# A change to a kernel

A Trainium2 kernel in raw Bass for eight cores. Each change is traced through the code before it is run; then its result is given, and at the end why.

## The inputs

From the reference program:

~~~python
D_MODEL = 2048
BATCH = 8
SEQ = 2048
DEPTH = 1
D_ATT = D_MODEL // 2
ATT_HEAD_DIM = 128
N_ATT_HEADS = D_ATT // ATT_HEAD_DIM
Q_BLOCK = 128
D_SSD = D_MODEL
SSD_HEAD_DIM = 64
N_SSD_HEADS = D_SSD // SSD_HEAD_DIM
SSD_GROUPS = 8
D_STATE = 128
CONV_K = 4
CHUNK = 128
D_XBC = D_SSD + 2 * SSD_GROUPS * D_STATE
D_MIX = D_ATT + D_SSD
PROJ_SIZES = (D_ATT, D_ATT, D_ATT, N_ATT_HEADS, D_ATT, D_SSD, D_XBC, N_SSD_HEADS)
D_PROJ = sum(PROJ_SIZES)
NORM_EPS = 1e-5
kernel_name = "fox_ssd_parallel_heads_deepnorm"
def setup_inputs(seed: int = 0) -> dict:
    key = jax.random.key(seed)
    ks = jax.random.split(key, 12)
    beta = (8.0 * DEPTH) ** -0.25
    x = jax.random.normal(ks[0], (BATCH, SEQ, D_MODEL), jnp.float32)
    w_in = jax.random.normal(ks[1], (DEPTH, D_MODEL, D_PROJ), jnp.float32) * D_MODEL ** -0.5
    b_forget = 2.0 + 0.5 * jax.random.normal(ks[2], (DEPTH, N_ATT_HEADS), jnp.float32)
    conv_w = jax.random.normal(ks[3], (DEPTH, CONV_K, D_XBC), jnp.float32) * CONV_K ** -0.5
    conv_b = 0.02 * jax.random.normal(ks[4], (DEPTH, D_XBC), jnp.float32)
    dt0 = jnp.exp(jax.random.uniform(ks[5], (DEPTH, N_SSD_HEADS), jnp.float32,
                                     math.log(1e-3), math.log(1e-1)))
    dt_bias = dt0 + jnp.log(-jnp.expm1(-dt0))
    a_log = jnp.log(jax.random.uniform(ks[6], (DEPTH, N_SSD_HEADS), jnp.float32, 1.0, 16.0))
    d_skip = 1.0 + 0.1 * jax.random.normal(ks[7], (DEPTH, N_SSD_HEADS), jnp.float32)
    ssd_norm_w = 1.0 + 0.1 * jax.random.normal(ks[8], (DEPTH, D_SSD), jnp.float32)
    w_out = jax.random.normal(ks[9], (DEPTH, D_MIX, D_MODEL), jnp.float32) * (D_MIX ** -0.5) * beta
    ln_g = 1.0 + 0.1 * jax.random.normal(ks[10], (DEPTH, D_MODEL), jnp.float32)
    ln_b = 0.02 * jax.random.normal(ks[11], (DEPTH, D_MODEL), jnp.float32)
    return {"x": x, "w_in": w_in, "b_forget": b_forget, "conv_w": conv_w, "conv_b": conv_b,
            "dt_bias": dt_bias, "a_log": a_log, "d_skip": d_skip, "ssd_norm_w": ssd_norm_w,
            "w_out": w_out, "ln_g": ln_g, "ln_b": ln_b}
~~~

## The kernel

This version passes the check below. Parts that the changes do not touch are left out, as marked.

~~~python
import math
import numpy as np
import ml_dtypes
import concourse.bass as bass
import concourse.mybir as mybir
from concourse.bass_utils import run_bass_kernel_spmd
F32 = mybir.dt.float32
BF16 = mybir.dt.bfloat16
I32 = mybir.dt.int32
AF = mybir.ActivationFunctionType
ALU = mybir.AluOpType
L = 2048
D = 2048
# ... lines 14 to 20 left out
class Buf:
    __slots__ = ("name", "w", "r", "excl")
    def __init__(self, name, excl=False):
        self.name = name
        self.w = None
        self.r = {}
        self.excl = excl
class Prog:
# ... lines 29 to 36 left out
    def _sem(self, key):
        if key not in self.cnt:
            self.cnt[key] = 0
            self.sem_order.append(key)
# ... lines 41 to 75 left out
    def op(self, eng, fn, reads=(), writes=(), signal=True):
# ... lines 77 to 89 left out
        self.ops[eng].append((waits, fn, (eng, 1) if signal else None))
        return tok
    def dma(self, eng, pairs, key, reads=(), writes=(), **kw):
# ... lines 93 to 95 left out
        for i, (o, a) in enumerate(pairs):
            def fn(e, o=o, a=a):
                return e.dma_start(out=o, in_=a, **kw)
            self.ops[eng].append((waits if i == 0 else {}, fn, (key, 16)))
# ... lines 100 to 105 left out
    def wait_all(self, eng, toks):
# ... lines 107 to 112 left out
        self.ops[eng].append((waits, None, None))
# ... lines 114 to 117 left out
    def emit(self):
        nc = self.nc
        from contextlib import ExitStack
# ... lines 121 to 141 left out
def inherit(news, olds):
    for n in news:
        for o in olds:
            for k, v in list(o.r.items()) + ([o.w] if o.w else []):
                if n.r.get(k, 0) < v:
                    n.r[k] = v
class Mem:
# ... lines 149 to 157 left out
    def alloc(self, shape, dtype, name="t"):
        esz = 2 if dtype == BF16 else 4
        nbytes = int(np.prod(shape[1:])) * esz
        off = (self.cur + 31) // 32 * 32
        self.offs[name] = off
        assert off + nbytes <= self.top, "SBUF overflow %s need %d at %d top %d" % (name, nbytes, off, self.top)
        self.cur = off + nbytes
        self.peak = max(self.peak, self.cur)
        self.n += 1
        return self.nc.alloc_sbuf_tensor_at("%s_%s%d" % (name, self.tag, self.n), list(shape), dtype, offset=off)
# ... lines 168 to 172 left out
def slab_plan():
# ... lines 174 to 180 left out
    plan.append(("fd", fd))
    for hp in range(4):
        plan.append(("vz%d" % hp, list(range(V0 + hp * 256, V0 + (hp + 1) * 256))
                     + list(range(ZA0 + hp * 256, ZA0 + (hp + 1) * 256))))
        for h in (2 * hp, 2 * hp + 1):
            plan.append(("qk%d" % h, list(range(Q0 + h * 128, Q0 + (h + 1) * 128))
                         + list(range(K0 + h * 128, K0 + (h + 1) * 128))))
    for g in range(8):
        plan.append(("z%d" % g, list(range(ZS0 + g * 256, ZS0 + (g + 1) * 256))))
        plan.append(("xs%d" % g, list(range(XBC0 + g * 256, XBC0 + (g + 1) * 256))))
        plan.append(("bc%d" % g, list(range(XBC0 + 2048 + g * 128, XBC0 + 2048 + (g + 1) * 128))
                     + list(range(XBC0 + 3072 + g * 128, XBC0 + 3072 + (g + 1) * 128))))
    offs = {}
    o = 0
    for name, cols in plan:
        offs[name] = (o, len(cols))
        o += 16 * len(cols)
# ... lines 198 to 204 stand in the diff
    for n, w in CP_FIELDS:
        offs[n] = (o, w)
        o += w
    return offs, o
def make_wpack(w_in):
    plan, offs, tot = slab_plan()
    wp = np.zeros((128, tot), np.float32)
    for name, cols in plan:
        o, W = offs[name]
        blk = np.zeros((D, W), np.float32)
        idx = np.array(cols)
        ok = idx >= 0
        blk[:, ok] = w_in[:, idx[ok]]
        wp[:, o:o + 16 * W] = blk.reshape(16, 128, W).transpose(1, 0, 2).reshape(128, 16 * W)
    return wp
def make_cpack(b_forget, conv_w, conv_b, dt_bias, a_log, d_skip, ssd_norm_w, ln_g, ln_b):
    offs, tot = cp_layout()
    cp = np.zeros((128, tot), np.float32)
    def put(name, arr):
        o, w = offs[name]
        cp[:, o:o + w] = arr
    put("ident", np.eye(128, dtype=np.float32))
    s = np.arange(128)[:, None]
    l = np.arange(128)[None, :]
    maskT = np.where(l >= s, 0.0, NEG).astype(np.float32)
    put("mask4", np.tile(maskT, (1, 4)))
    put("ones", np.ones((128, 512), np.float32))
    s127 = np.zeros((128, 128), np.float32)
    s127[127] = 1.0
    put("sel127", s127)
    selA = np.zeros((128, 8, 128), np.float32)
# ... lines 236 to 238 left out
    put("selAneg", selA.reshape(128, -1))
    pr = np.zeros((128, 3), np.float32)
# ... lines 241 to 246 left out
    put("prm3", pr)
    put("dskip", np.tile(d_skip[None, :], (128, 1)))
    put("normw", np.tile(ssd_norm_w[None, :], (128, 1)))
    put("lng", np.tile(ln_g[None, :], (128, 1)))
    put("lnb", np.tile(ln_b[None, :], (128, 1)))
    cbg = np.zeros((128, 512), np.float32)
# ... lines 253 to 264 stand in the diff
                           3072 + np.arange(g * 128, (g + 1) * 128)])
def make_convdg(conv_w):
    dgs = np.zeros((8, 128, 3, 4, 128), np.float32)
    r = np.arange(128)
    for g in range(8):
        wg = conv_w[:, group_channels(g)].reshape(4, 4, 128)
        for j in range(3):
            for k in range(4):
                dgs[g, r, j, k, r] = wg[k, j]
    return dgs.reshape(8, 128, 1536)
def build_program(dbg=False, phases=3):
# ... lines 276 to 278 left out
    x_tok = nc.dram_tensor("x_tok", [L, D], F32, kind="ExternalInput").ap()
    xT = nc.dram_tensor("xT", [D, L], F32, kind="ExternalInput").ap()
    wpack = nc.dram_tensor("wpack", [128, wtot], F32, kind="ExternalInput").ap()
    w_out = nc.dram_tensor("w_out", [3072, D], F32, kind="ExternalInput").ap()
    cpack = nc.dram_tensor("cpack", [128, ctot], F32, kind="ExternalInput").ap()
    out = nc.dram_tensor("out", [L, D], F32, kind="ExternalOutput").ap()
# ... lines 285 to 289 left out
    wob = nc.dram_tensor("wob", [128, 24, D], BF16, kind="Internal").ap()
# ... lines 291 to 299 left out
    mem = Mem(nc, nc.sbuf_base, nc.sbuf_top)
# ... lines 301 to 307 left out
    def MM(outap, lhsT, rhs, start, stop, reads, writes, signal=None):
        if signal is None:
            signal = stop
        return p.op("pe", lambda e: e.matmul(outap, lhsT, rhs, start=start, stop=stop), reads, writes, signal)
    def TR(outap, in_, ident, reads, writes, signal=True):
        return p.op("pe", lambda e: e.transpose(outap, in_, ident), reads, writes, signal)
    def ACT(outap, in_, func, reads, writes, bias=None, scale=1.0, accum=None):
        def fn(e):
            kw = {}
            if bias is not None:
                kw["bias"] = bias
            if accum is not None:
                kw["accum_out"] = accum
            return e.activation(out=outap, in_=in_, func=func, scale=scale, **kw)
        return p.op("act", fn, reads, writes)
    def TT(eng, outap, in0, in1, op, reads, writes):
        return p.op(eng, lambda e: e.tensor_tensor(out=outap, in0=in0, in1=in1, op=op), reads, writes)
    def TS(eng, outap, in0, s1, s2, op0, op1, reads, writes):
        def fn(e):
            if s2 is None:
                return e.tensor_scalar(out=outap, in0=in0, scalar1=s1, scalar2=None, op0=op0)
            return e.tensor_scalar(out=outap, in0=in0, scalar1=s1, scalar2=s2, op0=op0, op1=op1)
        return p.op(eng, fn, reads, writes)
    def STT(eng, outap, in0, scalar, in1, op0, op1, reads, writes):
        return p.op(eng, lambda e: e.scalar_tensor_tensor(out=outap, in0=in0, scalar=scalar, in1=in1,
                                                          op0=op0, op1=op1), reads, writes)
    def CPY(eng, outap, in_, reads, writes):
        if eng == "act":
            return p.op("act", lambda e: e.copy(out=outap, in_=in_), reads, writes)
        return p.op(eng, lambda e: e.tensor_copy(out=outap, in_=in_), reads, writes)
    b_xT = [[Buf("xT%d_%d" % (q, i)) for i in range(16)] for q in range(4)]
    xT_bf = mem.alloc([128, 4, 16, 512], BF16, "xT_bf")
    w_bf = nc.alloc_sbuf_tensor_at("w_out_bf", [128, 16, D], BF16, offset=(mem.base + 31) // 32 * 32)
    b_w = [Buf("w%d" % i) for i in range(24)]
    def xtile(kc, t):
        return xT_bf[:, t // 4, kc, (t % 4) * 128:(t % 4 + 1) * 128]
    w_v = w_out.rearrange("(kb p) n -> p kb n", p=128)
    ident_bf = mem.alloc([128, 128], BF16, "ident_bf")
    mask4_bf = mem.alloc([128, 512], BF16, "mask4")
    ident_f = mem.alloc([128, 128], F32, "ident_f")
    ones_f = mem.alloc([128, 128], F32, "ones_f")
# ... lines 349 to 355 stand in the diff
    offs_of = mem.offs
    b_prm = Buf("prm")
    slabs = [mem.alloc([128, 16, 256], BF16, "slab%d" % i) for i in range(2)]
    b_slab = [Buf("slab%d" % i) for i in range(2)]
    nb_tok = mem.alloc([128, 16, 32], F32, "nb_tok")
    dt_tok = mem.alloc([128, 16, 32], F32, "dt_tok")
    ea_tok = mem.alloc([128, 16, 32], F32, "ea_tok")
    cd_bc = mem.alloc([128, 32, 16], F32, "cd_bc")
    totc = mem.alloc([128, 16], F32, "totc")
    dtde = mem.alloc([128, 16, 32], F32, "dtde")
    b_ssdc = Buf("ssdc")
# ... lines 367 to 369 left out
    def SILU2(outap, psum_ap, reads, writes, in_view=None, tt_view=None):
# ... lines 371 to 375 left out
        STT("dve", outap, tv, 1.0, pv, ALU.add, ALU.mult, [b_tt[k]] + list(reads), writes)
    p.dma("pool", [(ident_bf[:, :], cp("ident"))], "constbf", writes=[b_const])
    p.dma("sp", [(ident_f[:, :], cp("ident")), (ones_f[:, :], cp("ones", 0, 128)), (prm[:, 0:3], cp("prm3")),
                 ], "constf", writes=[b_const, b_prm])
    b_dsk = Buf("dskip")
    p.dma("sp", [(dskip[:, :], cp("dskip"))], "dskip", writes=[b_dsk])
    TS("dve", dskip[:, :], dskip[:, :], 0.5, None, ALU.mult, None, [], [b_dsk])
# ... lines 383 to 394 left out
    qT = [mem.alloc([128, L], BF16, "qT0")]
# ... lines 396 to 398 left out
    b_q = [Buf("q%d" % i) for i in range(3)]; b_k = [Buf("k%d" % i) for i in range(3)]
    b_gz = [Buf("gz%d" % i) for i in range(2)]; b_vp = [Buf("vp%d" % i) for i in range(2)]
# ... lines 401 to 425 left out
    def vz_evac(bk, hp, t):
        vs, k = hp % 2, t % 2
        CPY("act", vp[vs][:, t, :, 0:128], banks[bk][:, 0:256].rearrange("p (a b) -> p a b", a=2),
            [bkb[bk]], [b_vp[vs]])
        ACT(ttb[k][:, 0:256], banks[bk][:, 256:512], AF.Tanh, [bkb[bk]], [b_tt[k]], scale=0.5)
        STT("dve", gz[vs][:, t, :], ttb[k][:, 0:256], 1.0, banks[bk][:, 256:512], ALU.add, ALU.mult,
            [b_tt[k], bkb[bk]], [b_gz[vs]])
# ... lines 433 to 435 left out
    def qk_evac(bk, h, j, g4):
        hs = h % 3
        if j == 0:
            ACT(qT[hs][:, g4 * 512:(g4 + 1) * 512], banks[bk][:, :], AF.Copy, [bkb[bk]], [b_q[hs]], scale=SCALE)
        else:
            CPY("dve", kT[hs][:, g4 * 512:(g4 + 1) * 512], banks[bk][:, :], [bkb[bk]], [b_k[hs]])
# ... lines 442 to 476 left out
    SP = mem.alloc([128, L], F32, "SP")
# ... lines 478 to 480 left out
    s127 = mem.alloc([128, 128], F32, "s127")
# ... lines 482 to 488 left out
    b_F = Buf("Fst"); b_Gtok = Buf("Gtok"); b_s127 = Buf("s127"); b_dG = Buf("dG"); b_cbg = Buf("cbg")
# ... lines 490 to 547 left out
    def start_fd(q):
# ... lines 549 to 552 left out
        ACT(SP[:, q * 512:(q + 1) * 512], banks[bk][:, :], AF.Exp, [bkb[bk], b_prm], [b_SP],
            bias=prm[:, 3:4], scale=prm[:, 1:2])
# ... lines 555 to 605 left out
    def gen_dt():
        bk = nextP()
        for c in range(16):
            TR(banks[bk][:, c * 32:(c + 1) * 32], dt0[0:32, c * 128:(c + 1) * 128], ident_f[0:32, 0:32],
               [b_dt0, b_const], [bkb[bk]], signal=(c == 15))
        CPY("dve", fl(dt_tok), banks[bk][:, :], [bkb[bk]], [b_dtt])
        yield
        TS("dve", dt0[0:32, :], dt0[0:32, :], prm[0:32, 4:5], None, ALU.mult, None, [b_prm], [b_dt0])
        yield
        for c in range(16):
            p.op("dve", lambda e, c=c: e.tensor_tensor_scan(
                out=dt0[0:32, c * 128:(c + 1) * 128], data0=ones_f[0:32, 0:1].to_broadcast([32, 128]),
                data1=dt0[0:32, c * 128:(c + 1) * 128], initial=0.0, op0=ALU.mult, op1=ALU.add),
                 [b_const], [b_dt0])
            if c % 4 == 3:
                yield
# ... lines 622 to 626 left out
        p.dma("sp", [(fl(cd_bc), tot_d.rearrange("h c -> (h c)").unsqueeze(0).to_broadcast([128, 512]))], "tot",
              reads=[b_totd], writes=[b_tot])
        yield
        bk = nextP()
        for c in range(16):
            TR(banks[bk][:, c * 32:(c + 1) * 32], dt0[0:32, c * 128:(c + 1) * 128], ident_f[0:32, 0:32],
               [b_dt0, b_const], [bkb[bk]], signal=(c == 15))
        CPY("dve", fl(ea_tok), banks[bk][:, :], [bkb[bk]], [b_at])
        yield
        TT("dve", dtde[:, :, :], cd_bc[:, :, :].rearrange("p h c -> p c h"), ea_tok[:, :, :], ALU.subtract,
           [b_tot, b_at], [b_ssdc])
        ACT(fl(cd_bc), fl(cd_bc), AF.Exp, [b_ssdc], [b_tot])
        yield
        ACT(fl(dtde), fl(dtde), AF.Exp, [b_ssdc], [b_ssdc])
        TS("dve", fl(dt_tok), fl(dt_tok), 0.5, None, ALU.mult, None, [], [b_dtt])
        TT("dve", fl(dtde), fl(dtde), fl(dt_tok), ALU.mult, [b_dtt], [b_ssdc])
        yield
        TS("dve", fl(nb_tok), fl(dt_tok), 1e-18, None, ALU.max, None, [b_dtt], [b_dta])
        ACT(fl(nb_tok), fl(nb_tok), AF.Ln, [b_dta], [b_dta])
        yield
        TT("dve", fl(nb_tok), fl(nb_tok), fl(ea_tok), ALU.subtract, [b_dta, b_at, b_tot], [b_ssdc])
        ACT(fl(ea_tok), fl(ea_tok), AF.Exp, [b_at, b_ssdc], [b_ssdc])
        TS("dve", fl(ea_tok), fl(ea_tok), 0.5, None, ALU.mult, None, [], [b_ssdc])
        inherit([b_q[2], b_k[2]], [b_dt0])
        yield
# ... lines 652 to 654 left out
    if phases >= 1:
        gz.append(mem.alloc([128, 16, 256], F32, "gz1"))
        vp.append(mem.alloc([128, 16, 2, 130], BF16, "vp1"))
# ... lines 658 to 662 left out
        dq = [nc.alloc_sbuf_tensor_at("dq0", [128, 512], F32, offset=offs_of["dt_tok"]),
              mem.alloc([128, 512], F32, "dq1"),
              nc.alloc_sbuf_tensor_at("dq2", [128, 512], F32, offset=offs_of["ident_f"])]
        dqo = [nc.alloc_sbuf_tensor_at("dqo%d" % i, [128, 512], BF16, offset=offs_of["tt%d" % i] + 1024)
               for i in range(2)]
        b_dqo = [Buf("dqo%d" % i) for i in range(4)]
        b_dq = [Buf("dq%d" % i) for i in range(3)]
        b_P = [Buf("P%d" % i) for i in range(3)]; b_acc = [Buf("acc%d" % i) for i in range(2)]
        b_rv = [Buf("rv%d" % i) for i in range(2)]; b_atg = [Buf("atg%d" % i) for i in range(2)]
        b_att = [Buf("att%d" % i) for i in range(2)]
        inherit(b_dq[1:2] + b_gz[1:] + b_vp[1:] + b_P + b_acc + b_rv + b_atg + b_att, start_bufs)
        p.op("dve", lambda e: e.memset(vp[1][:, :, :, 128:130], 2.0), [], [b_vp[1]])
        att_offs = dict(offs_of)
        in_att = [False]
        offs_of.update(att_offs)
        o = offs_of
        RA = Mem(nc, o["Fst"], o["qT0"])
        RA2 = Mem(nc, o["qT0"], o["gz0"])
        RB = Mem(nc, o["gz0"], o["vz_slab"])
# ... lines 682 to 684 left out
        RD2 = Mem(nc, o["gz1"], mem.top)
        for r_ in (RA, RA2, RB, RC, RD1, RE, RD2):
            r_.offs = offs_of
            r_.tag = "r"
        for i in (2, 3):
            slabs.append(RC.alloc([128, 16, 256], BF16, "slab%d" % i))
            b_slab.append(Buf("slab%d" % i))
        uT = RB.alloc([128, 4, 515], BF16, "uT")
# ... lines 693 to 698 stand in the diff
        B_tok = [RB.alloc([128, 4, 128], BF16, "B_tok%d" % i) for i in range(2)]
        xs_tok = [RB.alloc([128, 4, 256], BF16, "xs_tok%d" % i) for i in range(2)]
        gz_tok = [RB.alloc([128, 4, 256], BF16, "gz_tok%d" % i) for i in range(2)]
        dec_bf = [RE.alloc([128, 512], BF16, "dec%d" % i) for i in range(4)]
        dq.append(RE.alloc([128, 512], F32, "dq3"))
        dqo += [RE.alloc([128, 512], BF16, "dqo%d" % i) for i in (2, 3)]
        b_dq.append(Buf("dq3"))
# ... lines 706 to 710 left out
        st6 = [RA.alloc([128, 4, 6], F32, "st6%d" % i) for i in range(2)]
        mv = [RA.alloc([128, 2], F32, "mv%d" % i) for i in range(2)]
        sc2 = [RA.alloc([128, 2], F32, "sc2%d" % i) for i in range(2)]
        nmr = RA.alloc([128, 2], F32, "nmr")
        yn_bf = [RD1.alloc([128, 256], BF16, "yn%d" % i) for i in range(2)]
        ysm = [RD1.alloc([128, 2, 128], BF16, "ysm%d" % i) for i in range(2)]
# ... lines 717 to 723 stand in the diff
        xd = [RA2.alloc([128, 256], F32, "xd%d" % i) for i in range(2)]
        t1 = [RA.alloc([128, 256], F32, "t1%d" % i) for i in range(2)]
        t2 = [RA.alloc([128, 256], F32, "t2%d" % i) for i in range(2)]
        carry = RA.alloc([128, 256], F32, "carry")
        prev_bf = RA.alloc([128, 256], BF16, "prev_bf")
        b_nmr = Buf("nmr")
        def bufs(n, k):
            return [Buf("%s%d" % (n, i)) for i in range(k)]
        b_uT = bufs("uT", 4); b_dg = bufs("dg", 2); b_cbst = bufs("cbst", 2)
        b_BT = bufs("BT", 2); b_CT = bufs("CT", 2); b_Btok = bufs("Btok", 2)
        b_xs = bufs("xs", 2); b_gzt = bufs("gzt", 2)
        b_normw = bufs("normw", 2); b_cb = bufs("cb", 2); b_dec = bufs("dec", 4)
        b_MT = bufs("MT", 2); b_Xdd = bufs("Xdd", 2); b_xd = bufs("xd", 2); b_t1 = bufs("t1", 2)
        b_t2 = bufs("t2", 2); b_uf = bufs("uf", 6); b_carry = Buf("carry"); b_prev = Buf("prev")
# ... lines 738 to 750 left out
        def load_small(g):
            if g < 8:
                p.dma("sp", [(cbst[g % 2][0:2, :], cbs_d[:, g, :])], "cbst%d" % (g % 2), reads=[b_cbsd],
                      writes=[b_cbst[g % 2]])
# ... lines 755 to 761 left out
        def load_dec(i):
            if i < 128:
                p.dma("sp", [(dec_bf[i % 4][:, :], dec_d[i])], "dec%d" % (i % 4), reads=[b_decd[i]],
                      writes=[b_dec[i % 4]])
        def dq_of(i):
            return i % 3 if i % 3 < 2 or i < DQ_TURN else 3
        def dec_load(i):
            if i < 128:
                k = dq_of(i)
                p.dma("sp", [(dq[k][:, :], acs_d[i // 16, i % 16].rearrange("h l -> (h l)")
                              .unsqueeze(0).to_broadcast([128, 512]))], "dq%d" % k, reads=[b_acsd], writes=[b_dq[k]])
        def dec_add(i):
            if i < 128:
                k, g, c = dq_of(i), i // 16, i % 16
                v = dq[k][:, :].rearrange("p (a b) -> p a b", a=4)
                TT("pool", dq[k][:, :], dq[k][:, :], mask4_bf[:, :], ALU.add, [b_const], [b_dq[k]])
                TT("dve", v, v, nb_tok[:, c, 4 * g:4 * g + 4].unsqueeze(2).to_broadcast([128, 4, 128]), ALU.add,
                   [b_ssdc], [b_dq[k]])
        def dec_out(i):
            return i % 2 + (2 if i >= DQ_LAST else 0)
        def dec_exp(i):
            k, o_ = dq_of(i), dec_out(i)
            ACT(dqo[o_][:, :], dq[k][:, :], AF.Exp, [b_dq[k]], [b_dqo[o_]])
        def dec_store(i):
            o_ = dec_out(i)
            p.dma("sp", [(dec_d[i], dqo[o_][:, :])], "dqs%d" % o_, reads=[b_dqo[o_]], writes=[b_decd[i]])
        def bc4(ap2d):
            return ap2d.unsqueeze(2).to_broadcast([128, 4, 64])
        def v4(ap2d):
            return ap2d.rearrange("p (a b) -> p a b", a=4)
# ... lines 792 to 800 left out
        def later(k, fn):
            if in_att[0]:
                fn()
            else:
                defq.append([k + 1, fn])
        def tick(flush=False):
            ready = []
            for it in list(defq):
                it[0] -= 1
                if flush or it[0] <= 0:
                    defq.remove(it)
                    ready.append(it[1])
# ... lines 813 to 816 left out
        def SILU_L(outap, psum_ap, reads, writes, in_view=None, tt_view=None):
            k = tti[0] % 2
            tti[0] += 1
            ACT(ttb[k][:, :], psum_ap, AF.Tanh, reads, [b_tt[k]], scale=0.5)
            tv = ttb[k][:, :] if tt_view is None else tt_view(ttb[k][:, :])
            pv = psum_ap if in_view is None else in_view(psum_ap)
            later(1, lambda: STT("dve", outap, tv, 1.0, pv, ALU.add, ALU.mult, [b_tt[k]] + list(reads), writes))
        def gen_A(Q):
            g, q = Q // 4, Q % 4
            s, par = g % 2, Q % 2
            if q == 0:
                p.op("dve", lambda e: e.memset(uT[:, :, 0:3], 0.0), [], b_uT)
            else:
                CPY("dve", uT[:, :, 0:3], uT[:, :, 512:515], [], b_uT)
            if q == 0 and g > 0:
                pending.append(lambda: load_seq(3 * g + 3))
            sbc, sxs, sz = 3 * g, 3 * g + 1, 3 * g + 2
            def proj(j):
                k, j0 = ((sxs, 0), (sxs, 128), (sbc, 0), (sbc, 128))[j]
                slab, bs = slabs[k % 4], b_slab[k % 4]
                bk = openb[0] = nextA()
                for kc in range(16):
                    MM(banks[bk][:, :], slab[:, kc, j0:j0 + 128], xT_bf[:, q, kc, :],
                       kc == 0, kc == 15, [bs, b_xT[q][kc]], [bkb[bk]])
                    if kc % 4 == 3 and kc < 15:
                        yield 0.88
                openb[0] = None
                CPY("act", uT[:, j, 3:515], banks[bk][:, :], [bkb[bk]], [b_uT[j]])
                yield 0.88
            def conv_fm(j):
                dst, bd = (BT[par], b_BT[par]) if j == 2 else (CT[par], b_CT[par])
                bk = nextA()
                for k in range(4):
                    MM(banks[bk][:, :], dg[s][:, j * 4 + k, :], uT[:, j, k:k + 512],
                       k == 0, False, [b_dg[s], b_uT[j]], [bkb[bk]], signal=False)
                MM(banks[bk][:, :], cbst[s][:, j * 128:(j + 1) * 128], ones_bf[:, :], False, True,
# ... lines 853 to 868 stand in the diff
                   cbst[s][:, j * 128:(j + 1) * 128].unsqueeze(1).to_broadcast([128, 4, 128]), True, False,
                   [b_const2, b_cbst[s]], [bkb[bk]], signal=False)
                for cc in range(4):
                    for k in range(4):
                        MM(banks[bk][:, cc * 128:(cc + 1) * 128], uT[:, j, cc * 128 + k:cc * 128 + k + 128],
                           dg[s][:, j * 4 + k, :], False, cc == 3 and k == 3, [b_dg[s], b_uT[j]], [bkb[bk]],
                           signal=(cc == 3 and k == 3))
                r4 = lambda a: a.rearrange("p (a b) -> p a b", a=4)
                SILU_L(xs_tok[par][:, :, j * 128:(j + 1) * 128], banks[bk][:, :], [bkb[bk]], [b_xs[par]],
                      in_view=r4, tt_view=r4)
                yield 1.4
            def tr_B():
                p.dma("sp", [(B_tok[par][:, :, :], BT[par][:, :])], "btr%d" % par, reads=[b_BT[par]],
                      writes=[b_Btok[par]], transpose=True)
            def z_unit(c2):
                slab, bs = slabs[sz % 4], b_slab[sz % 4]
                bk = openb[0] = nextA()
                for cc in range(2):
                    t = 4 * q + 2 * c2 + cc
                    for kc in range(16):
# ... lines 889 to 891 left out
                        if kc % 8 == 7 and not (cc == 1 and kc == 15):
                            yield 0.89
                openb[0] = None
                SILU_L(gz_tok[par][:, 2 * c2:2 * c2 + 2, :].rearrange("p a b -> p (a b)"), banks[bk][:, :],
                      [bkb[bk]], [b_gzt[par]])
                yield 0.89
# ... lines 898 to 912 stand in the diff
            if Q == 31:
                inherit([b_mb[1]], [b_slab[2]])
                load_mb(1)
            yield from conv_tok(0)
            later(2, tr_B)
            zg = z_unit(0)
            yield from zg
            yield from conv_tok(1)
            if Q == 31:
                inherit([b_lng], b_uT + b_dg[0:1] + [b_cv])
                p.dma("sp", [(lng[:, :], cp("lng"))], "lng", writes=[b_lng])
            yield -1
            yield from z_unit(1)
            if g == 7:
                if q < 3:
                    pending.append(lambda: load_w(4 * q, 4 * q + 4))
                else:
                    load_w(12, 16)
                    inherit([b_xt[1]], [b_slab[3]])
# ... lines 932 to 935 left out
        def front(n):
            g, c, par, cq, i2 = idx(n)
            ck = slice(cq * 128, (cq + 1) * 128)
            MM(banks[0][:, 0:128], BT[par][:, ck], CT[par][:, ck], True, True, [b_BT[par], b_CT[par]], [bkb[0]])
            ACT(cb_bf[i2][:, :], banks[0][:, 0:128], AF.Copy, [bkb[0]], [b_cb[i2]], scale=0.25)
        def front_mid(n):
            g, c, par, cq, i2 = idx(n)
            hs4 = slice(4 * g, 4 * g + 4)
            TT("dve", MT_bf[i2][:, :].rearrange("p (a b) -> p a b", a=4),
               dec_bf[n % 4][:, :].rearrange("p (a b) -> p a b", a=4),
               cb_bf[i2][:, :].unsqueeze(1).to_broadcast([128, 4, 128]), ALU.mult,
               [b_dec[n % 4], b_cb[i2]], [b_MT[i2]])
            TT("pool", v4(Xdd[i2][:, :]), v4(xs_tok[par][:, cq, :]), bc4(dtde[:, c, hs4]), ALU.mult,
               [b_xs[par], b_ssdc], [b_Xdd[i2]])
            TT("pool", v4(xd[i2][:, :]), v4(xs_tok[par][:, cq, :]), bc4(dskip[:, hs4]), ALU.mult,
               [b_xs[par], b_dsk], [b_xd[i2]])
        def back_pe(n):
            g, c, par, cq, i2 = idx(n)
            yb = 1 + 3 * i2
            ck = slice(cq * 128, (cq + 1) * 128)
            for hl in range(4):
                MM(banks[yb][:, hl * 64:(hl + 1) * 64], MT_bf[i2][:, hl * 128:(hl + 1) * 128],
                   xs_tok[par][:, cq, hl * 64:(hl + 1) * 64], hl == 0, hl == 3 and c == 0,
                   [b_MT[i2], b_xs[par]], [bkb[yb]], signal=(hl == 3 and c == 0))
            if c < 15:
                MM(banks[5][:, 0:256], B_tok[par][:, cq, :], Xdd[i2][:, :], True, True,
                   [b_Btok[par], b_Xdd[i2]], [bkb[5]])
            if c > 0:
                MM(banks[yb][:, 256:512], CT[par][:, ck], prev_bf[:, :], False, True,
                   [b_CT[par], b_prev], [bkb[yb]])
        def back_ew(n):
# ... lines 967 to 974 stand in the diff
                STT("dve", carry[:, :], banks[5][:, 0:256], 0.5, carry[:, :], ALU.mult, ALU.add,
# ... lines 976 to 981 stand in the diff
                TT("dve", t2[i2][:, :], t1[i2][:, :], banks[yb][:, 0:256], ALU.add,
                   [b_t1[i2], bkb[yb]], [b_t2[i2]])
                TT("pool", t2[i2][:, :], t2[i2][:, :], xd[i2][:, :], ALU.add, [b_xd[i2]], [b_t2[i2]])
            else:
                TT("dve", t2[i2][:, :], xd[i2][:, :], banks[yb][:, 0:256], ALU.add,
                   [b_xd[i2], bkb[yb]], [b_t2[i2]])
            TT("pool", uf[n % 6][:, :], t2[i2][:, :], gz_tok[par][:, cq, :], ALU.mult, [b_t2[i2], b_gzt[par]],
               [b_uf[n % 6]])
        def post_sq(n):
            i2, i8 = n % 2, n % 8
            ACT(junk[:, :], uf[n % 6][:, :], AF.Square, [b_uf[n % 6]], [b_junk, b_ss[i8]], scale=1.0 / 16.0,
                accum=ss[:, i8:i8 + 1])
        def post_rs(n0, k):
# ... lines 995 to 997 left out
            TS("dve", x, x, 4.0 * EPS, None, ALU.add, None, [], bs)
            TS("dve", y.bitcast(I32), x.bitcast(I32), 1, None, ALU.logical_shift_right, None, bs, br)
            TS("dve", y.bitcast(I32), y.bitcast(I32), -1.0, 1597463007.0, ALU.mult, ALU.add, [], br)
            for _ in range(3):
                STT("dve", w, y, -0.5, y, ALU.mult, ALU.mult, br, [b_nrw])
                STT("dve", w, w, 1.0, x, ALU.mult, ALU.mult, bs, [b_nrw])
                STT("dve", y, w, 1.5, y, ALU.add, ALU.mult, [b_nrw], br)
        def post_yn(n):
            g, c, par, cq, i2 = idx(n)
            i8 = n % 8
            i3 = n % 3
            STT("dve", yn_bf[i3][:, :], uf[n % 6][:, :], rstd[:, i8:i8 + 1], normw[g % 2][:, :], ALU.mult, ALU.mult,
# ... lines 1010 to 1014 left out
        def post_st(n):
            g, c, par, cq, i2 = idx(n)
            i3 = n % 3
            bm = Buf("mix")
            mix_toks.append(p.dma("sp", [(mixs[c, :, 8 + 2 * g:10 + 2 * g, :], ysm[i3][:, :, :])],
                                  "ysm%d" % i3, reads=[b_ysm[i3]], writes=[bm]))
            b_mix[c].append(bm)
# ... lines 1022 to 1029 left out
        def run_A(upto, need_mark=False):
            while state["gen"] is not None and (state["spent"] < upto or (need_mark and not state["mark"])):
                v = next(state["gen"], None)
                tick(v is None or v < 0)
                if v is None:
                    state["gen"] = None
                    state["mark"] = True
                elif v < 0:
                    state["mark"] = True
                elif v == 0:
                    return
                else:
                    state["spent"] += v
        ssd_bufs = (b_cbst + b_BT + b_CT + b_Btok + b_xs + b_gzt + b_cb + b_dec
                    + b_MT + b_Xdd + b_xd + b_t1 + b_t2 + [b_carry, b_prev])
        out_toks = []
        def at(like, shape, dtype, name):
            off = offs_of[like]
            return nc.alloc_sbuf_tensor_at(name, shape, dtype, offset=off)
        early_b = b_uT + b_dg[0:1] + b_cbst[0:1] + [b_cv] + b_BT + b_CT + b_Btok + b_xs + b_gzt
        mb = [at("slab0", [128, 24, 128], BF16, "mb0"), at("slab2", [128, 24, 128], BF16, "mb1")]
        xt = [at("slab1", [128, D], F32, "xt0"), at("slab3", [128, D], F32, "xt1")]
        b_mb = bufs("mb", 3); b_xt = bufs("xt", 3)
        inherit([b_mb[0]], [b_slab[0]]); inherit([b_mb[1]], [b_slab[2]])
        lng = at("uT", [128, D], F32, "lng")
        b_lng = Buf("lng"); b_lnb = Buf("lnb"); b_st = bufs("st", 2); b_mv = bufs("mv", 2); b_sc2 = bufs("sc2", 2)
        late = {}
        def alloc_late():
            late["lnb"] = at("xs_tok0", [128, D], F32, "lnb")
            xt.append(at("cb_bf0", [128, D], F32, "xt2"))
            mb.append(at("BT0", [128, 24, 128], BF16, "mb2"))
            inherit([b_lnb, b_xt[2], b_mb[2]], ssd_bufs)
        def load_mb(t):
            if t < 16:
                p.dma("sp", [(mb[t % 3][:, :, :].rearrange("p k t -> p (k t)"), mixs[t].rearrange("p k t -> p (k t)"))],
                      "mb%d" % (t % 3), reads=b_mix[t], writes=[b_mb[t % 3]])
        def load_x(t):
            if t < 16:
                p.dma("sp", [(xt[t % 3][:, :], x_tok[t * 128:(t + 1) * 128, :])], "xt%d" % (t % 3),
# ... lines 1069 to 1071 left out
        def stats(t, n):
            rr = xt[t % 3][:, n * 512:(n + 1) * 512]
            p.op("dve", lambda e: e.bn_stats(out=st6[t % 2][:, n, :], in_=rr), [b_xt[t % 3]], [b_st[t % 2]])
        def finish(t):
# ... lines 1076 to 1080 left out
            r = xt[ms]
            p.op("dve", lambda e: e.bn_aggr(out=mv[sc][:, :], in_=st6[sc][:, :, :].rearrange("p a b -> p (a b)")),
                 [b_st[sc]], [b_mv[sc]])
            TS("dve", sc2[sc][:, 0:1], mv[sc][:, 1:2], EPS, None, ALU.add, None, [b_mv[sc]], [b_sc2[sc]])
# ... lines 1085 to 1088 left out
            inherit(b_pc, [b_xt[ms]])
            for i in ((3, 0, 1, 2) if t == 15 else (0, 1, 2, 3)):
                cs = slice(i * 512, (i + 1) * 512)
                pass
                if i < 3 or t < 15:
                    STT("dve", r[:, cs], r[:, cs], mv[sc][:, 0:1], lng[:, cs], ALU.subtract, ALU.mult,
                        [b_mv[sc], b_lng, b_xt[ms]], [b_pc[i]])
                    STT("dve", r[:, cs], r[:, cs], sc2[sc][:, 0:1], late["lnb"][:, cs], ALU.mult, ALU.add,
                        [b_sc2[sc], b_lnb], [b_pc[i]])
                else:
                    TS("dve", nmr[:, 0:1], mv[sc][:, 0:1], sc2[sc][:, 0:1], -1.0, ALU.mult, ALU.mult,
                       [b_mv[sc], b_sc2[sc]], [b_nmr])
                    ACT(r[:, cs], r[:, cs], AF.Identity, [b_nmr, b_sc2[sc], b_xt[ms]], [b_pc[i]],
                        bias=nmr[:, 0:1], scale=sc2[sc][:, 0:1])
                    TT("pool", r[:, cs], r[:, cs], lng[:, cs], ALU.mult, [b_lng], [b_pc[i]])
                    TT("pool", r[:, cs], r[:, cs], late["lnb"][:, cs], ALU.add, [b_lnb], [b_pc[i]])
                out_toks.append(p.dma("sp", [(out[t * 128:(t + 1) * 128, cs], r[:, cs])], "rr%d%d" % (ms, i),
                                      reads=[b_pc[i]]))
            inherit([b_xt[ms]], b_pc)
        def gen_out():
            for t in range(16):
# ... lines 1110 to 1115 left out
                def evac(n):
                    rr = xt[ms][:, n * 512:(n + 1) * 512]
                    STT("dve", rr, rr, ALPHA, banks[bk4[n]][:, :], ALU.mult, ALU.add, [bkb[bk4[n]]], [b_xt[ms]])
                    if t > 0:
                        stats(t, n)
                if t == 0:
                    order = list(range(12)) + list(range(16, 24))
                    for n in range(4):
                        for i, kb in enumerate(order):
                            mm(n, kb, i == 0, False)
                            if i % 5 == 4:
                                yield 1.1
                    for n in range(4):
# ... lines 1129 to 1131 left out
                        yield 0.9
                else:
                    for n in range(4):
                        for kb in range(24):
                            mm(n, kb, kb == 0, kb == 23)
                            if kb % 6 == 5 and kb < 23:
                                yield 1.3
# ... lines 1139 to 1141 left out
                        yield 1.3
                if t == 0:
                    while "lnb" not in late:
                        yield 0.0
                    p.dma("sp", [(late["lnb"][:, :], cp("lnb"))], "lnb", writes=[b_lnb])
# ... lines 1147 to 1151 left out
        def S_mm(i):
# ... lines 1153 to 1156 left out
            c0 = j * 128 if j > 0 else 0
# ... lines 1158 to 1167 left out
        def E_act(i):
# ... lines 1169 to 1171 left out
            c0 = j * 128 if j > 0 else 0
            ps = i % 3
            bias = G_tok[:, kb, h:h + 1] if j >= 0 else G_off[:, g - 1, kb, h:h + 1]
            ACT(Pb[ps][:, c0:512], banks[sb][:, c0:512], AF.Exp, [bkb[sb], b_Gtok], [b_P[ps]], bias=bias)
        def PV_mm(i):
# ... lines 1177 to 1181 left out
            ob = 4 if j < 0 else 6
# ... lines 1183 to 1192 left out
        def O_fin(h, g):
            s = g % 2
            vs, hl = (h // 2) % 2, h % 2
            for hf in range(2):
                dst = acc[s][:, 2 * hf:2 * hf + 2, 0:129]
                src = banks[6 + hf][:, :].rearrange("p (a b) -> p a b", a=2)[:, :, 0:129]
                if g > 0:
                    TT("dve", dst, src, dst, ALU.add, [bkb[6 + hf], b_acc[s]], [b_acc[s]])
                else:
                    CPY("dve", dst, src, [bkb[6 + hf]], [b_acc[s]])
            p.op("dve", lambda e: e.reciprocal(out=rv[s][:, :], in_=acc[s][:, :, 128]), [b_acc[s]], [b_rv[s]])
            for qb in range(4):
                STT("dve", atg[s][:, qb, :], acc[s][:, qb, 0:128], rv[s][:, qb:qb + 1],
                    gz[vs][:, 4 * g + qb, hl * 128:(hl + 1) * 128], ALU.mult, ALU.mult,
                    [b_acc[s], b_rv[s], b_gz[vs]], [b_atg[s]])
        def O_tr(h, g):
            s = g % 2
            a3 = (4 * h + g) % 2
            p.dma("sp", [(attst[a3][:, :].rearrange("p (a b) -> p a b", a=4),
                          atg[s][:, :, :].rearrange("p a b -> p (a b)"))], "attr%d" % a3, reads=[b_atg[s]],
                  writes=[b_att[a3]], transpose=True)
            stq.append((h, g))
            if len(stq) > 1:
                O_st(*stq.pop(0))
        def O_st(h, g):
            a3 = (4 * h + g) % 2
            bm = Buf("mix")
            mix_toks.append(p.dma("sp", [(mixs[4 * g:4 * g + 4, :, h, :].rearrange("t p w -> p t w"),
                                          attst[a3][:, :].rearrange("p (t w) -> p t w", t=4))], "att%d" % a3,
                                  reads=[b_att[a3]], writes=[bm]))
            for t in range(4 * g, 4 * g + 4):
                b_mix[t].append(bm)
# ... lines 1225 to 1233 left out
        def dec_step(i):
            if i < DQ_START:
                return
            if i == DQ_START:
                inherit(b_dq[0:1], [b_dtt, b_dta, b_ssdc])
                inherit(b_dq[2:3], [b_const, b_G, b_at, b_dt0, b_dtt])
# ... lines 1240 to 1251 left out
        for i, (h, g, kb) in enumerate(steps):
            i_pair = i % 80
            if i_pair == 0:
# ... lines 1255 to 1257 left out
                if hp == 3:
                    inherit(early_b, [b_gz[0], b_vp[0]])
                    inherit(b_slab[2:4], b_vz4)
                    inherit(b_dec + b_dq[3:4] + b_dqo[2:4], [b_q[2], b_k[2]])
                    inherit(b_tt, b_dqo[0:2])
                    load_seq(0)
                    load_dg(0)
                    p.dma("sp", [(cwb[:, :], cp("convbc"))], "cwb", writes=[b_cwb])
                    p.op("dve", lambda e: e.memset(cbst[0][:, :], 0.0), [], [b_cbst[0]])
                    p.dma("sp", [(cbst[0][0:2, :], cbs_d[:, 0, :])], "cbst0", reads=[b_cbsd], writes=[b_cbst[0]])
# ... lines 1268 to 1273 left out
            if i == 256:
                assert ndq[0] >= DQ_TURN
                inherit([b_const2], b_dq[2:3])
# ... lines 1277 to 1281 left out
                next(dtgen, None)
            dec_step(i)
            if i_pair == 79 and gen is not None:
                for _ in gen:
                    pass
            if i + 1 < len(steps):
                S_mm(i + 1)
# ... lines 1289 to 1295 stand in the diff
                front(1)
                front_mid(1)
            if gen is not None:
                while done < (i_pair + 1) * 128 // 80:
                    done += 1
                    next(gen, None)
            PV_mm(i)
            if kb == 4 * g - 1:
                O_off(h, g)
            if kb == 4 * g + 3:
                O_fin(h, g)
                trq.append((i + 3, h, g))
# ... lines 1308 to 1314 left out
            dec_exp(m)
            dec_store(m)
            dec_load(m + 3)
            dec_add(m + 1)
        start_gen(1)
        run_A(3.5)
# ... lines 1321 to 1327 stand in the diff
        p.op("dve", lambda e: e.memset(cbst[1][:, :], 0.0), [], [b_cbst[1]])
        A_COST = 25.7
        LAG = 5
        LEAD = 7.0
        for n in range(128 + LAG + 2):
            Q, cq = n // 4, n % 4
            if cq == 0 and n <= 124:
                run_to(Q + 1, 0.0)
# ... lines 1336 to 1348 left out
            def fill(part):
                upto = base + A_COST * part
                if n < 124 and upto > A_COST:
                    run_to(Q + 2, upto - A_COST)
# ... lines 1353 to 1386 left out
def kernel(x, w_in, b_forget, conv_w, conv_b, dt_bias, a_log, d_skip, ssd_norm_w, w_out, ln_g, ln_b):
    x = np.asarray(x, np.float32)
    wpack = make_wpack(np.asarray(w_in, np.float32)[0])
    cpack = make_cpack(np.asarray(b_forget, np.float32)[0], np.asarray(conv_w, np.float32)[0],
                       np.asarray(conv_b, np.float32)[0], np.asarray(dt_bias, np.float32)[0],
                       np.asarray(a_log, np.float32)[0], np.asarray(d_skip, np.float32)[0],
                       np.asarray(ssd_norm_w, np.float32)[0], np.asarray(ln_g, np.float32)[0],
                       np.asarray(ln_b, np.float32)[0])
    wo = np.ascontiguousarray(np.asarray(w_out, np.float32)[0])
    cdg = make_convdg(np.asarray(conv_w, np.float32)[0])
    nc, _, _ = build_program()
    in_maps = []
    for b in range(NCORES):
        in_maps.append({"x_tok": np.ascontiguousarray(x[b]), "xT": np.ascontiguousarray(x[b].T),
                        "wpack": wpack, "w_out": wo, "cpack": cpack, "convdg": cdg})
    res = run_bass_kernel_spmd(nc, in_maps, core_ids=list(range(NCORES)))
    return np.stack([np.asarray(r["out"], np.float32) for r in res.results], axis=0)
~~~

## The check

Each version is built for the chip and then run in the instruction-level simulator with its race detector on. The run must end, and the outputs must be finite and agree with the reference within bounds. A version can fail by a data race, a semaphore race, a deadlock, NaN or inf, wrong values, a read of memory that it has not written, or a refusal by the build. The simulator fills memory that was never written with NaN and refuses most reads of bytes that still belong to an earlier tile.

## Change 1, to the kernel above

~~~diff
--- before.py
+++ after.py
@@ -198,7 +198,7 @@
     return plan, offs, o
 CP_FIELDS = [("ident", 128), ("mask4", 512), ("ones", 512), ("selAneg", 1024),
              ("sel127", 128), ("prm3", 3), ("dskip", 32), ("normw", 2048), ("lng", 2048),
-             ("lnb", 2048), ("convbg", 512), ("convbc", 40)]
+             ("lnb", 2048), ("convbg", 512), ("convbc", 80)]
 def cp_layout():
     offs = {}
     o = 0
@@ -253,12 +253,13 @@
     for g in range(8):
         cbg[g] = conv_b[group_channels(g)]
     put("convbg", cbg)
-    cbc = np.zeros((128, 8, 5), np.float32)
-    for g in range(8):
-        ch = 3072 + g * 128 + np.arange(128)
-        cbc[:, g, 0:4] = conv_w[:, ch].T
-        cbc[:, g, 4] = conv_b[ch]
-    put("convbc", cbc.reshape(128, 40))
+    cbc = np.zeros((128, 2, 8, 5), np.float32)
+    for b in range(2):
+        for g in range(8):
+            ch = 3072 - 1024 * b + g * 128 + np.arange(128)
+            cbc[:, b, g, 0:4] = conv_w[:, ch].T
+            cbc[:, b, g, 4] = conv_b[ch]
+    put("convbc", cbc.reshape(128, 80))
     return cp
 def group_channels(g):
     return np.concatenate([np.arange(g * 256, (g + 1) * 256), 2048 + np.arange(g * 128, (g + 1) * 128),
@@ -349,7 +350,7 @@
     ones_bf = mem.alloc([128, 512], BF16, "ones_bf")
     prm = mem.alloc([128, 8], F32, "prm")
     dskip = mem.alloc([128, 32], F32, "dskip")
-    cwb = mem.alloc([128, 40], F32, "cwb")
+    cwb = mem.alloc([128, 80], F32, "cwb")
     b_cwb = Buf("cwb")
     b_const = Buf("const")
     b_const2 = Buf("const2")
@@ -693,6 +694,8 @@
         dg = [RB.alloc([128, 12, 128], BF16, "dg0"), RD1.alloc([128, 12, 128], BF16, "dg1")]
         cv = RB.alloc([128, 512], F32, "cv")
         b_cv = Buf("cv")
+        cv2 = RA2.alloc([128, 512], F32, "cv2")
+        b_cv2 = Buf("cv2")
         cbst = [RB.alloc([128, 512], BF16, "cbst0"), RD1.alloc([128, 512], BF16, "cbst1")]
         BT = [RB.alloc([128, 512], BF16, "BT%d" % i) for i in range(2)]
         CT = [RB.alloc([128, 512], BF16, "CT%d" % i) for i in range(2)]
@@ -717,7 +720,8 @@
         yn_bf.append(RD1.alloc([128, 256], BF16, "yn2"))
         ysm.append(RD1.alloc([128, 2, 128], BF16, "ysm2"))
         w_ex = RD2.alloc([128, 8, D], BF16, "w_ex")
-        uf = [RD2.alloc([128, 256], F32, "uf%d" % i) for i in range(6)]
+        uf = [RD2.alloc([128, 256], F32, "uf%d" % i) for i in range(5)]
+        uf.append(nc.alloc_sbuf_tensor_at("uf5", [128, 256], F32, offset=offs_of["dq3"]))
         cb_bf = [RA2.alloc([128, 128], BF16, "cb_bf%d" % i) for i in range(2)]
         MT_bf = [RA2.alloc([128, 512], BF16, "MT%d" % i) for i in range(2)]
         Xdd = [RA2.alloc([128, 256], BF16, "Xdd%d" % i) for i in range(2)]
@@ -853,16 +857,16 @@
                    [b_cbst[s], b_const], [bkb[bk]])
                 SILU_L(dst[:, :], banks[bk][:, :], [bkb[bk]], [bd])
                 yield 1.1
-            def conv_C():
-                c0 = g * 5
-                ACT(cv[:, :], uT[:, 3, 0:512], AF.Identity, [b_uT[3], b_cwb], [b_cv], bias=cwb[:, c0 + 4:c0 + 5],
+            def conv_ew(j, buf, bb, outap, ob):
+                c0 = (8 * (3 - j) + g) * 5
+                ACT(buf[:, :], uT[:, j, 0:512], AF.Identity, [b_uT[j], b_cwb], [bb], bias=cwb[:, c0 + 4:c0 + 5],
                     scale=cwb[:, c0:c0 + 1])
                 def taps():
                     for k in range(1, 4):
-                        STT("dve", cv[:, :], uT[:, 3, k:k + 512], cwb[:, c0 + k:c0 + k + 1], cv[:, :], ALU.mult,
-                            ALU.add, [b_uT[3], b_cwb], [b_cv])
+                        STT("dve", buf[:, :], uT[:, j, k:k + 512], cwb[:, c0 + k:c0 + k + 1], buf[:, :], ALU.mult,
+                            ALU.add, [b_uT[j], b_cwb], [bb])
                 later(1, taps)
-                later(3, lambda: SILU_L(CT[par][:, :], cv[:, :], [b_cv], [b_CT[par]]))
+                later(3, lambda: SILU_L(outap, buf[:, :], [bb], ob))
             def conv_tok(j):
                 bk = nextA()
                 MM(banks[bk][:, :].rearrange("p (a b) -> p a b", a=4), ones_bf[:, 0:128],
@@ -898,15 +902,19 @@
             yield from proj(3)
             for i_, v in enumerate(proj(2)):
                 if i_ == 0:
-                    conv_C()
+                    conv_ew(3, cv, b_cv, CT[par][:, :], [b_CT[par]])
                 yield v
             if q == 3:
                 pending.append(lambda: load_seq(3 * g + 4))
             if Q == 31:
                 inherit([b_xt[0]], [b_slab[1]])
                 load_x(0)
-            yield from proj(0)
-            yield from conv_fm(2)
+            for i_, v in enumerate(proj(0)):
+                if i_ == 0 and Q > 0:
+                    conv_ew(2, cv2, b_cv2, BT[par][:, :], [b_BT[par]])
+                yield v
+            if Q == 0:
+                yield from conv_fm(2)
             yield from proj(1)
             if q == 3:
                 pending.append(lambda: load_seq(3 * g + 5))
@@ -967,8 +975,6 @@
             g, c, par, cq, i2 = idx(n)
             yb = 1 + 3 * i2
             hs4 = slice(4 * g, 4 * g + 4)
-            if 0 < c < 15:
-                TT("dve", v4(carry[:, :]), v4(carry[:, :]), bc4(cd_bc[:, hs4, c]), ALU.mult, [b_ssdc], [b_carry])
             if c == 0:
                 TS("dve", carry[:, :], banks[5][:, 0:256], 0.5, None, ALU.mult, None, [bkb[5]], [b_carry])
             elif c < 15:
@@ -976,6 +982,8 @@
                     [bkb[5]], [b_carry])
             if c < 15:
                 CPY("act", prev_bf[:, :], carry[:, :], [b_carry], [b_prev])
+            if c < 14:
+                TT("pool", v4(carry[:, :]), v4(carry[:, :]), bc4(cd_bc[:, hs4, c + 1]), ALU.mult, [b_ssdc], [b_carry])
             if c > 0:
                 TT("dve", v4(t1[i2][:, :]), v4(banks[yb][:, 256:512]), bc4(ea_tok[:, c, hs4]), ALU.mult,
                    [bkb[yb], b_ssdc], [b_t1[i2]])
@@ -1289,7 +1297,7 @@
             if hp == 3 and i_pair >= 12:
                 run_A(A_COST * (i_pair - 11) / 64)
             if hp == 3 and i_pair == 76:
-                inherit(b_cb + b_MT + b_Xdd + b_xd, [b_q[0], b_k[0]])
+                inherit([b_cv2] + b_cb + b_MT + b_Xdd + b_xd, [b_q[0], b_k[0]])
                 run_A(1e9)
                 front(0)
                 front_mid(0)
@@ -1321,7 +1329,7 @@
         for _, h2, g2 in trq:
             O_tr(h2, g2)
         O_st(*stq.pop(0))
-        att_bufs = (b_dq[1:2] + [b_F, b_Gtok, b_const] + b_q + b_k + b_gz + b_vp + b_P + b_acc + b_rv + b_atg + b_att)
+        att_bufs = (b_dq[1:4] + b_dqo + [b_F, b_Gtok, b_const] + b_q + b_k + b_gz + b_vp + b_P + b_acc + b_rv + b_atg + b_att)
         inherit(b_dg[1:] + b_cbst[1:] + b_normw[1:] + b_yn + b_ysm + b_w[16:24] + b_uf + b_t1 + b_t2 + [b_carry, b_prev] + b_normw[0:1] + [b_junk, b_nrw, b_nmr] + b_ss + b_rstd + b_st + b_mv
                 + b_sc2, att_bufs)
         p.dma("sp", [(normw[0][:, :], cp("normw", 0, 256))], "normw0", writes=[b_normw[0]])
~~~

### Trace

1. The diff in order.
 - `convbc` goes from 40 to 80 columns, and `cbc` becomes `[128, 2, 8, 5]`.
 - `cwb` grows by 160 B per partition.
 - `cv2` (2048 B) is allocated in `RA2`, ahead of `cb_bf`.
 - `uf5` moves from `RD2` to the offset of `dq3`.
 - `conv_C` becomes `conv_ew(j, ...)`. Channel block 2 uses it for Q > 0, and `conv_fm(2)` remains for Q = 0.
 - The `carry` scaling moves from DVE before the add to Pool after the `prev_bf` copy, indexed `c + 1`.
 - `b_cv2` joins the inherit at `i_pair == 76`.
 - `att_bufs` gains `b_dq[2:4]` and `b_dqo`.

2. Tap table. Block b = 0 has channels 3072 + g*128 (C), and b = 1 has 2048 + g*128 (B). `c0 = (8 * (3 - j) + g) * 5` gives 0..35 for j = 3 and 40..75 for j = 2, so the last column read is 79. `group_channels` puts B at j = 2 and C at j = 3. The widths agree: 2*8*5 = 80, and the `cwb` DMA takes the whole field.

3. Is `BT` written before `tr_B` and `front` use it? `conv_ew(2)` runs before the first yield of `proj(0)`. `later(1)` stores count 2, so the taps are issued at tick 2. `later(3)` stores 4, so the Tanh is issued at tick 4, and its own `later(1)` issues the final STT at tick 6, inside `proj(1)` (ticks 5 to 8). `conv_tok(0)` gives tick 9, and only then is `tr_B` queued. The write is therefore recorded on `b_BT[par]` before `tr_B` reads it. uT[:, 2] was filled by `proj(2)`, and its next halo copy comes in the next quarter, declared on `b_uT`. The order holds.

4. Is `cv2` touched while attention still owns qT0/kT0? Q = 0 takes `conv_fm(2)`. Q = 1 starts at `start_gen(1)`, after the attention loop, and `b_cv2` inherited `b_q[0], b_k[0]` at `i_pair == 76` of hp = 3. The last head with h % 3 == 0 is 6; pair 3 has 40 steps per head, so at step 76 head 7 is running in slot 1. This closes.

5. Carry. Before, c = 1..14 multiplied by `cd_bc[.., c]` and then added. Now c = 0..13 multiplies by `cd_bc[.., c + 1]` after the `prev_bf` copy.
 - c = 0: set, copy, times cd[1].
 - c = 1: add, copy, times cd[2].
 - c = 13: add, copy, times cd[14].
 - c = 14: add, copy, no multiply.
 - c = 15: nothing touches it, and c = 0 of the next group overwrites it.

 The product sequence is unchanged. Pool reads only SBUF. `b_carry` is declared as written by Pool, read by the act copy and written by the next DVE STT, so each handoff is tracked.

6. `uf5` at `dq3`: 1024 B inside 2048 B. `dq3` is used at the latest in the late `dec_exp(m)`/`dec_load(m + 3)` lines, which stand before `att_bufs` is built. `b_uf` inherits `att_bufs`, which now contains `b_dq[3]`. The old owner is waited for.

7. Space in `RA2 = Mem(nc, o["qT0"], o["gz0"])`. `qT0` takes 2048*2 = 4096 B, and a `kT0` of the same shape brings this to 8192 B. The lines between `qT0` and the `b_q` line are left out, but only three are missing, and kT, gz and vp all need a first element there. `RA2` users inherit only `b_q[0], b_k[0]`, which matches a region made of exactly those two. Contents now: cv2 2048, cb 512, MT 2048, Xdd 1024, xd 2048, total 7680 B. The allocations fit.

8. Which tiles are placed by the name of an `RA2` tile? `xt.append(at("cb_bf0", [128, D], F32, "xt2"))` takes 2048*4 = 8192 B from the offset of `cb_bf0`. Before the change `cb_bf0` sat at qT0 + 0 (as the printed `RA2` allocations show) and xt2 covered qT0..qT0+8192, ending exactly at gz0. Now `cv2` is allocated first, so `cb_bf0` is at qT0 + 2048 and xt2 covers qT0+2048..qT0+10240. `at` calls `alloc_sbuf_tensor_at` directly, so the `Mem` top assertion does not see it.

9. What lives at gz0..gz0+2048? `RB` starts at `gz0`, and its first tile is `uT`, so uT is at gz0. Then `lng = at("uT", [128, D], F32, "lng")` covers gz0..gz0+8192. Columns 1536..2047 of xt2 are therefore the same bytes as columns 0..511 of lng. The other named placements still fit: mb2 at BT0 needs 6144 B, which is BT, CT and B_tok; lnb at xs_tok0 needs 8192 B, which is xs_tok and gz_tok.

10. Does anything order the two? `b_xt[2]` inherits `ssd_bufs`, which holds neither `b_lng` nor `b_uT`. `b_lng` inherits `b_uT + b_dg[0:1] + [b_cv]`, with no `b_xt[2]`. lng is loaded once, at Q = 31. `load_x(2)` fills xt2 by DMA while `finish(0)` and `finish(1)` read `lng[:, cs]` with cs = 0:512 on DVE. The exact place of each `load_x` call after `load_x(0)` is left out. For a later trip, `load_x(5)` refills xt2 once the out DMAs of t = 2 are done; its waits come from `b_xt[2]` alone, while `finish(3)` and `finish(4)` read lng in the same span. The lng load and the x load are both sp DMAs, and the Trainium skill, on DMA bandwidth and descriptors, says one queue does not order two DMAs; only a completion semaphore does.

11. Could a DVE wait cover it by chance? A wait on xt2's last accesses reaches back to the DVE and DMA work of tile 2, not forward to the lng reads of tiles 3 and 4. Those reads stay unordered with the DMA write of tile 5. The values suffer as well: after the first xt2 load, ln_g columns 0..511 hold x data, so outputs in those columns go wrong.

12. Weighing. The conv rewrite, the carry move, `uf5` and the inherits all close. The shift of `cb_bf0` by 2048 B pushes xt2 over the head of lng. The overlap rests on kT0 being the only tile between qT0 and gz0, which the sizes support. The detector should report the unordered DMA write against the DVE read (or the lng load) before any output comparison, with wrong values as the second choice.

Verdict before the run: it fails with a data race (chance of passing: 7 in 100).

### Result

The version failed with a data race.

~~~text
RaceCondition: Single-core race (core 0)
READ(lng_177) without proper synchronization with prior op WRITE(xt2_179) that updates s127 to 16, but this READ only waited on s127 >= 0. The prior op is SDMA packets on HWDGE queue of SP (qSPDynamicHW) engines 0,1,2,3,4,5,6,7,8,9,10,11,12,13,14,15 (#792 on engine 0).
Prior Instruction I-23856 :  SP DMACopy out=[dt.float32@xt2_179_set:[[2048, 128], [1, 2048]]] in=[dt.float32@x_tok_set+524288:[[2048, 128], [1, 2048]]] queue=qSPDynamicHW mode=Copy oob_is_err=True cce_op=AluOpType.bypass single_packet=False ant_dge_precooked=True  update:S[s127]+=16
Current Instruction I-20160 : DVE TensorScalarPtr out=[dt.float32@xt0_175_set:[[2048, 128], [1, 512]]] in=[dt.float32@xt0_175_set:[[2048, 128], [1, 512]], dt.float32@mv0_r8_141_set:[[2, 128], [1, 1]], dt.float32@lng_177_set:[[2048, 128], [1, 512]]] op0=AluOpType.subtract reverse0=False op1=AluOpType.mult reverse1=False apply_transpose=False is_tensor_scalar_addr=False is_scalar_tensor_tensor=True is_tensor_tensor_scan=False negate_second_output=False  update:S[s3]++1
~~~

## Trying a fix

Steps 8 to 10 found it. `x_tok_set+524288` is row 256, so I-23856 is `load_x(2)` writing `xt2_179`; I-20160 is a `finish` STT reading `lng_177`. A repair must return `cb_bf0` to `qT0` and, with `cv2` then under xt2, order `b_cv2` before it.

~~~diff
--- before.py
+++ after.py
@@ -695,5 +695,4 @@
         cv = RB.alloc([128, 512], F32, "cv")
         b_cv = Buf("cv")
-        cv2 = RA2.alloc([128, 512], F32, "cv2")
         b_cv2 = Buf("cv2")
         cbst = [RB.alloc([128, 512], BF16, "cbst0"), RD1.alloc([128, 512], BF16, "cbst1")]
@@ -727,4 +726,5 @@
         Xdd = [RA2.alloc([128, 256], BF16, "Xdd%d" % i) for i in range(2)]
         xd = [RA2.alloc([128, 256], F32, "xd%d" % i) for i in range(2)]
+        cv2 = RA2.alloc([128, 512], F32, "cv2")
         t1 = [RA.alloc([128, 256], F32, "t1%d" % i) for i in range(2)]
         t2 = [RA.alloc([128, 256], F32, "t2%d" % i) for i in range(2)]
@@ -1050,5 +1050,5 @@
                     state["spent"] += v
         ssd_bufs = (b_cbst + b_BT + b_CT + b_Btok + b_xs + b_gzt + b_cb + b_dec
-                    + b_MT + b_Xdd + b_xd + b_t1 + b_t2 + [b_carry, b_prev])
+                    + b_MT + b_Xdd + b_xd + b_t1 + b_t2 + [b_carry, b_prev, b_cv2])
         out_toks = []
         def at(like, shape, dtype, name):
~~~

`cb_bf0` returns to qT0, so xt2's 8192 B end at gz0 again and miss lng. `cv2` takes bytes 5632 to 7680 of the region, whose total stays 7680 B. xt2 covers it, and `b_cv2` in `ssd_bufs` makes its load wait for the last taps and SILU. The left-out schedule lines around `BT` and `uf5` could still hide a second fault, but the printed order and inherits favour a pass. Chance of passing: 88 in 100.

The patched version passed the check.

The pass confirms that the reported race is gone; the patched version was not run on a chip. The move cures the overlap and gives up nothing of the change. `b_cv2` in `ssd_bufs` orders real shared bytes, but no run tested that hunk alone. The range 5632 to 7680 assumes that no left-out line allocates in `RA2`, and the end at gz0 that only `kT0` follows `qT0`. The try's "must" is too strong: placing xt2 by the name `cv2` in change 1 would also start it at qT0, with the same `b_cv2` entry in `ssd_bufs`.

## Why change 1 failed

The deciding rule is the code's: it adds a wait between two accesses only when they are declared on the same `Buf` or on ones joined through `inherit`, and `at` places a tile by another tile's offset without a region check. Before the change addresses alone kept xt2 off lng.

A chip is harmed too: the x load and later residual writes replace ln_g values before they are used, and the Trainium skill's architecture overview says that engines synchronize only through semaphores.

The trace in hindsight. The forecast was right, by the true cause. Steps 8 and 9 decided it. The sizes in step 7 recount to 7680 B, and in step 9 mb2 (6144 B) and lnb (8192 B) fit as stated. Step 7 inferred from left-out lines that an 8192 B stretch lies between qT0 and gz0; the reported pair of xt2 and lng confirms an overlap, and the pass of the patched version agrees with that size. Step 10 left the place of `load_x` open; the message shows the tile 2 load, likely against `finish(0)`. The later pair of step 11, tile 5 against tiles 3 and 4, is not the one reported.

To carry over. When a tile is inserted in a region, recompute every raw placement that takes its offset from a later tile's name: add its full byte size and compare its end with the next region's tiles and the buffers it inherits.
